# A change to a kernel

A Trainium2 kernel in raw Bass. Each change is traced through the code before it is run; then its result is given, and at the end why.

## The inputs

From the reference program:

~~~python
D_MODEL = 1024
BATCH = 1
SEQ = 256
DEPTH = 2
N_META = 16
CHUNK = 128
RET_HEADS = 8
RET_DK = D_MODEL // (2 * RET_HEADS)
RET_DV = 2 * RET_DK
SB_HEADS = 8
SB_DH = D_MODEL // (2 * SB_HEADS)
D_FF = ((8 * D_MODEL // 3 + 255) // 256) * 256
ROPE_BASE = 10000.0
EPS = 1e-6
COL_SIZES = [RET_HEADS * RET_DK, RET_HEADS * RET_DK, RET_HEADS * RET_DV, RET_HEADS * RET_DV,
             SB_HEADS * SB_DH, SB_HEADS * SB_DH, SB_HEADS * SB_DH, D_MODEL, D_MODEL]
D_IN = int(sum(COL_SIZES))
SPLITS = [int(s) for s in np.cumsum(COL_SIZES)[:-1]]
kernel_name = "hybrid_retention_stickbreaking_macaron"
_drawn_inputs = setup_inputs
def setup_inputs(seed: int = 0) -> dict:
    key = jax.random.key(seed)
    ks = jax.random.split(key, 20)
    f32 = jnp.float32
    def w(k, shape, fan_in):
        return jax.random.normal(k, shape, f32) * fan_in ** -0.5
    def gain(k, shape):
        return 1.0 + 0.01 * jax.random.normal(k, shape, f32)
    return {
        "x": jax.random.normal(ks[0], (BATCH, SEQ, D_MODEL), f32),
        "meta": jax.random.normal(ks[1], (N_META, D_MODEL), f32),
        "ffn1_norm": gain(ks[2], (DEPTH, D_MODEL)),
        "ffn1_w_gu": w(ks[3], (DEPTH, D_MODEL, 2 * D_FF), D_MODEL),
        "ffn1_w_down": w(ks[4], (DEPTH, D_FF, D_MODEL), D_FF),
        "mix_norm": gain(ks[5], (DEPTH, D_MODEL)),
        "w_in": w(ks[6], (DEPTH, D_MODEL, D_IN), D_MODEL),
        "ret_gn": gain(ks[7], (DEPTH, RET_HEADS * RET_DV)),
        "w_ret_proj": w(ks[8], (DEPTH, RET_HEADS * RET_DV, D_MODEL), RET_HEADS * RET_DV),
        "w_sb_proj": w(ks[9], (DEPTH, SB_HEADS * SB_DH, D_MODEL), SB_HEADS * SB_DH),
        "w_out": w(ks[10], (DEPTH, D_MODEL, D_MODEL), D_MODEL),
        "ffn2_norm": gain(ks[11], (DEPTH, D_MODEL)),
        "ffn2_w_gu": w(ks[12], (DEPTH, D_MODEL, 2 * D_FF), D_MODEL),
        "ffn2_w_down": w(ks[13], (DEPTH, D_FF, D_MODEL), D_FF),
        "final_norm": gain(ks[14], (D_MODEL,)),
    }
def setup_inputs(seed=0):
    import zlib
    import numpy as np
    out = dict(_drawn_inputs(seed))
    spreads = {}
    factors = {'ffn1_norm': 7.91, 'mix_norm': 5.114, 'ret_gn': 8.0, 'ffn2_norm': 8.0, 'final_norm': 5.756}
    for name, (base, spread) in spreads.items():
        noise = np.random.default_rng([zlib.crc32(name.encode()), seed]).standard_normal(out[name].shape)
        drawn = base * np.exp(spread * noise) if base else spread * noise
        out[name] = __import__('jax').numpy.asarray(drawn.astype(out[name].dtype))
    for name, factor in factors.items():
        out[name] = (out[name] * factor).astype(out[name].dtype)
    return out
~~~

## The kernel

This version passes the check below. Parts that the changes do not touch are left out, as marked.

~~~python
from contextlib import ExitStack
import concourse.bass as bass
import numpy as np
from concourse import mybir
F32 = mybir.dt.float32
F32R = mybir.dt.float32r
ALU = mybir.AluOpType
ACT = mybir.ActivationFunctionType
P = 128
D = 1024
DEPTH = 2
N_META = 16
SEQ = 256
T = N_META + SEQ
HEADS = 8
DK = 64
DV = 128
D_FF = 2816
EPS = 1e-6
DC = D // P
FC = D_FF // P
ITERS = FC // 2
BLOCKS = 8
PIECE = BLOCKS * P
RING = 4
# ... lines 26 to 29 left out
SCORES = T + (T - P)
GU = 4 * ITERS
QUADS = 2
FFN = GU + QUADS * ITERS
# ... lines 34 to 38 left out
Y_STEPS = [(j, kind, pr, half) for j, (kind, pr) in enumerate(Y_UNITS) for half in range(2 if kind == "r" else 1)]
Y_BANKS = [0, 2, 4]
S_Y = 2 * U_Y
S_OUT = S_Y + len(Y_STEPS)
# ... lines 43 to 45 left out
PER_LAYER = 2 * FFN + MIX
UNITS = U_Y - U_V + len(Y_UNITS)
PAIRS = DC // 2
ADDS = PAIRS - 1
RET0, SB0 = 24, 37
RET_TAIL, SB_TAIL = 20, 36
# ... lines 52 to 58 stand in the diff
WARM = 5
STACKED = HEADS // 2
KEPT_MASKS = 3
OUT_TOK = [N_META, N_META + P]
C_COS, C_SIN, C_DECAY = 0, T, 2 * T
C_TAIL = C_DECAY + HEADS * T
C_ONES, C_IDENT, C_NEG, C_CUM, C_ALL, C_NEG_TAIL, C_CUM_TAIL, C_LAST = (P * i for i in range(8))
SQUARES = 8 * P
def trunk(nc, stream, h_in, gn_gains, tables, squares, h_out):
    with ExitStack() as ctx:
        def sb(name, shape, dt=F32):
            return ctx.enter_context(nc.sbuf_tensor(name, shape, dt))
        def sem(name):
            return ctx.enter_context(nc.semaphore(name))
        raw = sb("raw", [P, RING, PIECE])
        w_hi = sb("w_hi", [P, RING, PIECE], F32R)
        w_lo = sb("w_lo", [P, RING, PIECE], F32R)
        gain_h = sb("gain_h", [P, GAINS + DC * T])
        gain = gain_h[:, 0:GAINS].rearrange("p (n c) -> p n c", c=DC)
        h = gain_h[:, GAINS:].rearrange("p (c t) -> p c t", t=T)
        xh = sb("xh", [P, DC, T], F32R)
        xl = sb("xl", [P, DC, T], F32R)
        gh = sb("gh", [P, FC, T], F32R)
        gl = sb("gl", [P, FC, T], F32R)
        RET_C, SB_C, MERGE_C = 0, 8, 12
        qs = sb("qs", [P, 4, 2, T], F32R)
        rk = sb("rk", [P, 4 * T])
        rv_gb = sb("rv_gb", [P, DC * T])
        rv = rv_gb[:, 0:2 * D].rearrange("p (i f) -> p i f", i=2)
        rg = sb("rg", [P, DC, T])
# ... lines 89 to 116 left out
        ms = sb("ms", [P, T])
# ... lines 118 to 121 left out
        rs, rr = gv[:, 0, :], gv[:, 1, :]
        ssq_hi, ssq_lo = gh[:, FC - 1, :], gl[:, FC - 1, :]
        rs_hi, rs_lo = gh[:, MERGE_C, :], gl[:, MERGE_C, :]
        r_cos, r_sin = scl[:, 0, :], scl[:, 1, :]
        rn = xg[:, 1, 0, :]
        hg = rg[:, :, 0:SEQ]
        out_tok = rv[:, :, :]
        last_squares = act
        sa = ssq[:, :, :].rearrange("p a t -> p (a t)")[:, 0:SCORES]
# ... lines 131 to 140 left out
        bank = ctx.enter_context(nc.psum_tensor("bank", [P, 8, 512], F32))
        cos, sin = table[:, C_COS:C_COS + T], table[:, C_SIN:C_SIN + T]
        ones, ident = (square[:, c:c + P] for c in (C_ONES, C_IDENT))
# ... lines 144 to 189 left out
        raw_ready = [sem(f"raw_ready{i}") for i in range(RING)]
        hi_ready, lo_ready, piece_done = sem("hi_ready"), sem("lo_ready"), sem("piece_done")
        gn_gains_in, table_in, squares_in = sem("gn_gains_in"), sem("table_in"), sem("squares_in")
        raw_first, hi_first, lo_first, x_half = sem("raw_first"), sem("hi_first"), sem("lo_first"), sem("x_half")
        h_loaded = [sem(f"h_loaded{p}") for p in range(PAIRS)]
        pads_ready, masks_ready, out_stored = sem("pads_ready"), sem("masks_ready"), sem("out_stored")
        gained, last_half, last_sq, last_sum, sums_done = (sem("gained"), sem("last_half"), sem("last_sq"),
# ... lines 197 to 203 stand in the diff
        gate_scaled, gate_act, up_gated = sem("gate_scaled"), sem("gate_act"), sem("up_gated")
        g_val, gh_ready, g_ready = sem("g_val"), sem("gh_ready"), sem("g_ready")
        unit_evicted, swapped, rot_cos, rot_sin, rotated = sem("unit_evicted"), sem("swapped"), sem("rot_cos"), sem("rot_sin"), sem("rotated")
# ... lines 207 to 209 left out
        rs_ready, rs_split, ret_var = sem("rs_ready"), sem("rs_split"), sem("ret_var")
        ln_ready, rr_ready, rn_ready, gated, rh_ready, ret_ready = (sem("ln_ready"), sem("rr_ready"), sem("rn_ready"),
                                                                  sem("gated"), sem("rh_ready"), sem("ret_ready"))
        z_masked, z_done, sa_step, sp_made, sp_ready = sem("z_masked"), sem("z_done"), sem("sa_step"), sem("sp_made"), sem("sp_ready")
# ... lines 214 to 231 left out
        def _(sp_):
            def load(j, n):
                sp_.dma_start(raw[:, j, :], stream[n]).then_inc(raw_ready[j], 16)
            def load_h(p):
                c0, c1 = GAINS + 2 * p * T, GAINS + 2 * (p + 1) * T
                sp_.dma_start(gain_h[:, c0:c1], h_in[:, c0:c1]).then_inc(h_loaded[p], 16)
            sp_.dma_start(raw[:, 0, 0:HALF], stream[0, :, 0:HALF]).then_inc(raw_first, 16)
            sp_.dma_start(raw[:, 0, HALF:], stream[0, :, HALF:]).then_inc(raw_ready[0], 16)
# ... lines 240 to 244 left out
            sp_.dma_start(square[:, :], squares[:, 0:C_NEG]).then_inc(squares_in, 16)
            sp_.dma_start(staged, squares[:, C_NEG:SQUARES]).then_inc(squares_in, 16)
            for j in range(RING):
                sp_.wait_ge(lo_ready, j + 1)
                load(j, RING + j)
            sp_.dma_start(table[:, :], tables).then_inc(table_in, 16)
            sp_.dma_start(gn_gain[:, :, :], gn_gains).then_inc(gn_gains_in, 16)
            with sp_.Fori(2, DEPTH * PER_LAYER // RING) as i:
                for j in range(RING):
                    sp_.wait_ge(lo_ready, i * RING + (j - RING + 1))
# ... lines 255 to 264 stand in the diff
            pool.memset(eps[:, :], EPS).then_inc(pads_ready, 1)
            pool.memset(rqz_tail[:, :, :, :], 0.0).then_inc(pads_ready, 1)
            pool.memset(sqz_tail[:, :, :, :], 0.0).then_inc(pads_ready, 1)
            pool.memset(sv_cols[:, :, :, :], 0.0).then_inc(pads_ready, 1)
# ... lines 269 to 283 left out
            def place_tail_queries(dst, queries, placed):
                pool.wait_ge(pads_ready, 3)
                for i, f0 in enumerate((0, DK)):
                    mm = pool.tensor_copy(dst[f0:f0 + DK, :, i, :], all_pairs(queries)[f0:f0 + DK, :, TAIL0:T])
                mm.then_inc(placed, 1)
# ... lines 289 to 311 left out
        def _(eng):
            def raw_count(n, slot):
                return (n - slot) * (16 // RING) + 16
            def split_hi(n, slot, first=False):
                if not first:
                    eng.wait_ge(piece_done, n - (RING - 1))
                eng.wait_ge(raw_ready[slot], raw_count(n, slot))
                eng.activation(w_hi[:, slot, :], raw[:, slot, :], ACT.Copy).then_inc(hi_ready, 1)
# ... lines 320 to 346 left out
            def ffn(l, f):
                fi = l * 2 + f
                off = 0 if f == 0 else FFN + MIX
                base = l * PER_LAYER + off
# ... lines 351 to 355 left out
                def hidden_hi(it):
                    eng.wait_ge(g_val, fi * ITERS + it + 1)
                    eng.activation(gh[:, bass.ds(it * 2, 2), q0:T], gv[:, :, q0:T], ACT.Copy).then_inc(gh_ready, 1)
                for j in range(4):
# ... lines 360 to 364 left out
                    split_hi(base + (j + RING), (off + j) % RING)
                silu(0)
                hidden_hi(0)
                with eng.Fori(1, ITERS) as it:
                    for j in range(4):
                        split_hi(base + it * 4 + (j + RING), (off + j) % RING)
# ... lines 371 to 374 left out
                for q in range(QUADS):
                    for c in range(ITERS):
# ... lines 377 to 379 left out
                        if not last or s + RING < FFN:
                            split_hi(base + (s + RING), (off + s) % RING)
            def rounded_output(l, hd, qf):
                f0 = DK * (hd % 2)
                eng.wait_ge(sbo_joined, l * HEADS + (hd + 1))
                eng.activation(gh[f0:f0 + DK, SB_C + hd // 2, qf:T], bank[f0:f0 + DK, 7, qf:T], ACT.Copy).then_inc(sbh_ready, 1)
            def mixer(l):
                base = l * PER_LAYER + FFN
                qf = first_query(l)
# ... lines 389 to 395 stand in the diff
                        squares_hi(l * 3 + 1, 0)
                    if s == 2:
                        rms(l * 3 + 1, 0)
                    if s == 2 * U_V:
                        eng.preload_act_table_set("silu_and_others")
                    if s % 2 and u < U_V:
# ... lines 402 to 404 left out
                        for q in range(4):
                            a, b = 32 * q, 32 * (q ^ 1)
                            eng.activation(crossed[u % 2][b:b + 32, :, q0:T], bank[a:a + 32, unit_banks(u):unit_banks(u) + 2, q0:T],
                                           ACT.Copy).then_inc(swapped, 1)
                    k = s // 2 - 1 - U_SV
                    if s % 2 == 0 and 0 <= k < 2:
                        eng.wait_ge(v_turned, l * 6 + (4 + k + 1))
                        if k == 0:
                            eng.activation(sv[:, :, :], bank[:, 6, :].rearrange("p (i f) -> p i f", i=2), ACT.Copy).then_inc(v_ready, 1)
                        else:
                            for m in range(2):
                                eng.activation(value_part(m, False), turned_values(m), ACT.Copy).then_inc(sv_hi, 1)
                            eng.activation(sv_tail[:, :], bank[:, 7, 3 * P:4 * P], ACT.Copy).then_inc(sv_tail_ready, 1)
# ... lines 418 to 421 left out
                    if s == RET_TAIL + 2:
                        eng.wait_ge(ret_tail_o, l + 1)
                        eng.activation(ro_tail[:, :], bank[:, 5, P:2 * P], ACT.Copy).then_inc(ro_tail_ready, 1)
                    if s == RET0:
                        eng.preload_act_table_set("natural_log_exp_and_others")
                    if s == SB_TAIL:
                        eng.wait_ge(z_tail_done, l + 1)
                        eng.activation(sa_tail, bank[:, 7, 0:P], ACT.Abs).then_inc(sa_tail_step, 1)
                        eng.wait_ge(sa_tail_step, 3 * l + 1)
                        eng.activation(sa_tail, sa_tail, ACT.Exp, scale=-1.0).then_inc(sa_tail_step, 1)
                        eng.wait_ge(sa_tail_step, 3 * l + 2)
                        eng.activation(sa_tail, sa_tail, ACT.Ln, bias=1.0).then_inc(sa_tail_step, 1)
                    if s == SB_TAIL + 2:
                        eng.wait_ge(sums_tail_ready, l + 1)
                        eng.activation(weight_tail[:, :], bank[:, 7, 0:P], ACT.Exp).then_inc(pa_tail_ready, 1)
                    if s == SB_TAIL + 3:
                        eng.wait_ge(sbo_tail_done, l + 1)
                        eng.activation(so_tail[:, :], bank[:, 7, 2 * P:3 * P], ACT.Copy).then_inc(so_tail_ready, 1)
                    hd = (s - RET0 - 3) // 2
# ... lines 441 to 446 stand in the diff
                        eng.activation(ro[:, qf:T], bank[:, 5, qf:T], ACT.Copy).then_inc(ro_ready, 1)
                        eng.activation(rs[:, qf:T], bank[:, 5, qf:T], ACT.Square).then_inc(rs_ready, 1)
                        eng.activation(rs_hi[:, qf:T], bank[:, 5, qf:T], ACT.Square).then_inc(rs_ready, 1)
                    hd = (s - RET0 - 2) // 2
                    if (s - RET0) % 2 == 0 and 0 <= hd < HEADS:
                        eng.wait_ge(ret_var, l * HEADS + (hd + 1))
# ... lines 453 to 467 stand in the diff
                            rounded_output(l, hd, qf)
                        else:
                            f0 = DK * (hd % 2)
                            eng.wait_ge(sbo_done, l * HEADS + (hd + 1))
                            eng.activation(so_low[f0:f0 + DK, qf:T], bank[DK - f0:2 * DK - f0, 7, qf:T], ACT.Copy).then_inc(so_low_ready, 1)
                    hd = (s - SB0 - 1) // 2
                    if (s - SB0) % 2 == 1 and 0 <= hd < HEADS:
                        eng.wait_ge(cum_done, l * HEADS + (hd + 1))
                        eng.activation(pa[:, qf:], bank[:, 6, qf:SCORES], ACT.Exp).then_inc(pa_ready, 1)
                        if hd >= STACKED:
                            eng.activation(pa_hi[:, qf:], bank[:, 6, qf:SCORES], ACT.Exp).then_inc(pa_hi_ready, 1)
                        if KEPT_MASKS - 1 <= hd < HEADS - 1:
# ... lines 480 to 484 left out
                            eng.activation(bank[:, 6, qf:SCORES], z_mask[:, qf:], ACT.Copy).then_inc(z_masked, 1)
                    hd = (s - SB0 - 3) // 2
                    if (s - SB0) % 2 == 1 and STACKED <= hd < HEADS:
                        rounded_output(l, hd, qf)
                    k = s - (SB0 + 2 * HEADS)
# ... lines 490 to 494 left out
                    if S_Y <= s < S_OUT and Y_STEPS[s - S_Y][1] == "s":
# ... lines 496 to 498 left out
                        eng.activation(gh[:, c:c + 2, qf:T], ga[:, 2 * k:2 * k + 2, qf:T], ACT.Copy).then_inc(yh_ready, 1)
                    if s == S_OUT - 1:
                        eng.preload_act_table_set("sqrt_and_others")
                    for branch, keys, queries in ((0, rk, sk), (1, sk, rk)):
                        for unit in range(2):
# ... lines 504 to 519 left out
                            if s == Q_HI[branch][unit]:
# ... lines 521 to 525 left out
                                for i, f0 in enumerate((0, DK)):
                                    eng.activation(qs[f0:f0 + DK, 2 * unit:2 * unit + 2, i, qf:T],
                                                   pair_of(queries, 2 * unit)[f0:f0 + DK, :, qf:T], ACT.Copy).then_inc(q_hi, 1)
# ... lines 529 to 532 left out
            for p in range(2):
                c0, c1 = (GAINS + 2 * p * T if p else 0), GAINS + 2 * (p + 1) * T
                eng.dma_start(gain_h[:, c0:c1], h_in[:, c0:c1]).then_inc(h_loaded[p], 16)
            eng.preload_act_table_set("sqrt_and_others")
            eng.wait_ge(raw_first, 16)
            eng.activation(w_hi[:, 0, 0:HALF], raw[:, 0, 0:HALF], ACT.Copy).then_inc(hi_first, 1)
# ... lines 539 to 541 left out
            eng.activation(w_hi[:, 0, HALF:], raw[:, 0, HALF:], ACT.Copy).then_inc(hi_ready, 1)
            eng.wait_ge(h_loaded[1], 16)
            hi_of_h(0, 1, 0)
            split_hi(1, 1, first=True)
# ... lines 546 to 549 left out
            split_hi(2, 2, first=True)
            squares_of_h(0, 0, 0)
            squares_of_h(0, 1, 0)
            split_hi(3, 3, first=True)
            squares_of_h(0, 2, 0)
            squares_of_h(0, 3, 0)
            eng.wait_ge(pads_ready, 1)
# ... lines 557 to 567 stand in the diff
            def split_lo(n, slot):
                eng.wait_ge(hi_ready, n + 1)
                eng.tensor_tensor(w_lo[:, slot, :], raw[:, slot, :], w_hi[:, slot, :].bitcast(F32),
                                  ALU.subtract).then_inc(lo_ready, 1)
            def lo_of_chunk(rnd, c, q0, done):
                eng.wait_ge(xh_ready, rnd * DC + (c + 1))
                eng.scalar_tensor_tensor(xl[:, c, q0:T], h[:, c, q0:T], gain[:, rnd, c:c + 1], xh[:, c, q0:T].bitcast(F32),
                                         ALU.mult, ALU.subtract).then_inc(done, 1)
# ... lines 576 to 578 left out
            def squares_lo(rnd, q0):
                eng.wait_ge(ssq_hi_ready, rnd)
                eng.tensor_tensor(ssq_lo[:, q0:T], ssq[:, 0, q0:T], ssq_hi[:, q0:T].bitcast(F32), ALU.subtract).then_inc(ssq_split, 1)
            def norm_factor(rnd, q0, b):
                eng.wait_ge(ssum_done, rnd + 1)
                eng.tensor_scalar(ms[:, q0:T], bank[:, b, q0:T], 1.0 / DC, EPS, ALU.mult, ALU.add).then_inc(ms_ready, 1)
                eng.wait_ge(rms_ready, rnd + 1)
                eng.reciprocal(r[:, q0:T], r[:, q0:T]).then_inc(r_ready, 1)
            def update_h(rnd, p, b, factor, q0, final=False):
                c = 2 * p
                eng.scalar_tensor_tensor(h[:, c:c + 2, q0:T], pair(b, q0), factor, h[:, c:c + 2, q0:T],
                                         ALU.mult, ALU.add).then_inc(h_new, 1)
# ... lines 591 to 596 left out
            def gain_of(rnd, c):
                eng.tensor_scalar(hg[:, c, :], h[:, c, N_META:T], gain[:, rnd, c:c + 1], None, ALU.mult).then_inc(gained, 1)
            def last_pair(rnd, n):
                for i, c in enumerate((DC - 2, DC - 1)):
# ... lines 601 to 608 left out
            def constants_in():
# ... lines 610 to 614 left out
                for c in (0, T):
                    mm = eng.tensor_copy(z_mask[:, c:c + P], staged[:, 0:P])
                mm.then_inc(masks_ready, 1)
            def ffn(l, f):
                fi = l * 2 + f
                off = 0 if f == 0 else FFN + MIX
                base = l * PER_LAYER + off
# ... lines 622 to 675 left out
            def mixer(l):
                base = l * PER_LAYER + FFN
# ... lines 678 to 680 left out
                def times_cos(u):
# ... lines 682 to 685 left out
                    eng.tensor_tensor(upright[u % 2][:, :, q0:T], pair(unit_banks(u), q0), twice(r_cos, q0), ALU.mult).then_inc(rot_cos, 1)
                def rotate(k):
                    q0 = first_kept(k, qf)
                    tk, uk = crossed[k % 2], upright[k % 2]
                    eng.tensor_tensor(tk[:, :, q0:T], tk[:, :, q0:T], twice(r_sin, q0), ALU.mult).then_inc(rot_sin, 1)
# ... lines 691 to 694 left out
                for s in range(MIX):
# ... lines 696 to 698 left out
                    if s == 3:
                        norm_factor(l * 3 + 1, 0, MIX_SUM_BANK)
                        eng.wait_ge(r_ready, l * 3 + 2)
                        eng.tensor_tensor(r_cos, cos, r[:, :], ALU.mult).then_inc(r_rotary, 1)
                        eng.tensor_tensor(r_sin, sin, r[:, :], ALU.mult).then_inc(r_rotary, 1)
# ... lines 704 to 708 left out
                    hd = (s - RET0 - 3) // 2
                    if (s - RET0) % 2 == 1 and 0 <= hd < HEADS:
# ... lines 711 to 713 left out
                        eng.tensor_tensor(rn[:, qf:T], ro[:, qf:T], rr[:, qf:T], ALU.mult).then_inc(rn_ready, 1)
                        eng.wait_ge(rn_ready, l * HEADS + (hd + 1))
                        eng.wait_ge(rg_ready, l * PAIRS + (hd // 2 + 1))
                        eng.scalar_tensor_tensor(rn[:, qf:T], rn[:, qf:T], gn_gain[:, bass.ds(l, 1), hd], rg[:, hd, qf:T],
                                                 ALU.mult, ALU.mult).then_inc(gated, 1)
                    hd = (s - RET0 - 4) // 2
                    if (s - RET0) % 2 == 0 and 0 <= hd < HEADS:
# ... lines 721 to 730 stand in the diff
                            eng.scalar_tensor_tensor(whole_or_hi, bank[:, 7, 0:P], 0.0, sa_tail, ALU.max, ALU.add).then_inc(sp_tail_made, 1)
                        eng.wait_ge(sp_tail_made, 2 * l + 2)
                        eng.tensor_tensor(sp_tail_lo, sp_tail, sp_tail_hi.bitcast(F32), ALU.subtract).then_inc(sp_tail_ready, 1)
# ... lines 734 to 737 left out
                    hd = (s - SB0 - 3) // 2
                    if (s - SB0) % 2 == 1 and STACKED <= hd < HEADS:
                        eng.wait_ge(pa_hi_ready, l * STACKED + (hd - STACKED + 1))
                        eng.tensor_tensor(pa_lo[:, qf:], pa[:, qf:], pa_hi[:, qf:].bitcast(F32), ALU.subtract).then_inc(pa_split, 1)
                    hd = (s - SB0 - 1) // 2
                    if (s - SB0) % 2 == 1 and 0 <= hd < HEADS:
                        eng.wait_ge(sa_step, l * 3 * HEADS + 3 * (hd + 1))
                        eng.tensor_tensor(sa[3 * P // 4:P, SCORES - TAIL:], sa[3 * P // 4:P, SCORES - TAIL:],
                                          sums_tail[3 * P // 4:P, TAIL * hd:TAIL * hd + TAIL], ALU.add).then_inc(sa_joined, 1)
                        eng.wait_ge(sa_joined, l * HEADS + (hd + 1))
                        for whole_or_hi in (sp, sp_hi):
                            eng.scalar_tensor_tensor(whole_or_hi[:, qf:], bank[:, 6, qf:SCORES], 0.0, sa[:, qf:],
# ... lines 750 to 756 stand in the diff
                        c, f0 = SB_C + hd // 2, DK * (hd % 2)
                        eng.tensor_tensor(gl[f0:f0 + DK, c, qf:T], bank[f0:f0 + DK, 7, qf:T],
                                          gh[f0:f0 + DK, c, qf:T].bitcast(F32), ALU.subtract).then_inc(sb_ready, 1)
                    if S_Y < s < S_OUT:
                        j, kind, k, half = Y_STEPS[s - S_Y - 1]
                        if kind == "r" and half:
                            eng.wait_ge(sig_ready, l * 2 * PAIRS + (2 * k + 2))
                            c = 2 * k
                            eng.tensor_tensor(ga[:, c:c + 2, qf:T], pair(Y_BANKS[j % 3], qf), ga[:, c:c + 2, qf:T],
                                              ALU.mult).then_inc(unit_evicted, 1)
                    def merged_lo(k):
                        c = MERGE_C + 2 * k
                        eng.wait_ge(yh_ready, l * PAIRS + (k + 1))
                        eng.tensor_tensor(gl[:, c:c + 2, qf:T], ga[:, 2 * k:2 * k + 2, qf:T],
                                          gh[:, c:c + 2, qf:T].bitcast(F32), ALU.subtract).then_inc(y_ready, 1)
                    if S_Y < s < S_OUT and Y_STEPS[s - S_Y - 1][1] == "s":
                        merged_lo(Y_STEPS[s - S_Y - 1][2])
                    eng.wait_ge(piece_done, base + (s + 1))
# ... lines 775 to 835 left out
                    hd = (s - RET0 - 1) // 2
                    if (s - RET0) % 2 == 1 and 0 <= hd < HEADS:
# ... lines 838 to 842 left out
                    hd = (s - SB0 - 3) // 2
                    if (s - SB0) % 2 == 1 and 0 <= hd < HEADS:
# ... lines 845 to 851 left out
                    for branch, keys, queries in ((0, rk, sk), (1, sk, rk)):
                        for unit in range(2):
                            if s == K_LO[branch][unit]:
                                eng.wait_ge(k_hi, l * 8 + 4 * branch + 2 * (unit + 1))
                                for i, f0 in enumerate((0, DK)):
                                    eng.tensor_tensor(stacks(gl, branch, unit, f0, i), keys_of(keys, unit, f0),
                                                      stacks(gh, branch, unit, f0, i).bitcast(F32), ALU.subtract).then_inc(k_lo, 1)
                            if s == Q_LO[branch][unit]:
                                eng.wait_ge(q_hi, l * 8 + 4 * branch + 2 * (unit + 1))
                                for i, f0 in enumerate((0, DK)):
                                    eng.tensor_tensor(qs[DK - f0:2 * DK - f0, 2 * unit:2 * unit + 2, i, qf:T],
                                                      pair_of(queries, 2 * unit)[f0:f0 + DK, :, qf:T],
# ... lines 864 to 870 stand in the diff
                        f0 = DK * (hd % 2)
                        eng.wait_ge(so_added, l * STACKED + (hd - STACKED + 1))
                        eng.wait_ge(so_low_ready, l * STACKED + (hd - STACKED + 1))
                        eng.tensor_tensor(bank[f0:f0 + DK, 7, qf:T], bank[f0:f0 + DK, 7, qf:T], so_low[f0:f0 + DK, qf:T],
                                          ALU.add).then_inc(sbo_joined, 1)
                    if s == 2 * (U_SV + 2):
                        eng.wait_ge(sv_hi, 2 * l + 2)
                        for m in range(2):
                            eng.tensor_tensor(value_part(m, True), turned_values(m), value_part(m, False).bitcast(F32),
                                              ALU.subtract).then_inc(sv_split, 1)
                    k = s // 2 - 1 - U_V
                    if s % 2 == 0 and 0 <= k < 4:
                        turned = bank[:, 4, :].rearrange("p (i m f) -> p i m f", i=2, m=2)
# ... lines 884 to 886 left out
                        eng.tensor_reduce(vsum[:, 0:2, :], turned, mybir.AxisListType.X, ALU.add).then_inc(v_summed, 1)
# ... lines 888 to 890 left out
                        eng.scalar_tensor_tensor(rv[:, 0:2, 256 * k:256 * k + 256].rearrange("p i (m f) -> p i m f", m=2),
                                                 vsum[:, 0:2, :].unsqueeze(3).to_broadcast([P, 2, 2, P]), -1.0 / DV, turned,
                                                 ALU.mult, ALU.add).then_inc(v_ready, 1)
                        if k == 3:
                            eng.wait_ge(v_summed, l * 5 + 5)
                            eng.scalar_tensor_tensor(rv_tail[:, :], vsum[:, 2, 0:1].to_broadcast([P, P]), -1.0 / DV,
                                                     bank[:, 5, 3 * P:4 * P], ALU.mult, ALU.add).then_inc(rv_tail_ready, 1)
                    hd = (s - RET0) // 2
                    if (s - RET0) % 2 == 0 and 0 <= hd < HEADS:
# ... lines 900 to 903 left out
                        eng.tensor_tensor(dec[:, qf:T], bank[:, 4, qf:T], table[:, c + qf:c + T], ALU.mult).then_inc(ret_decayed, 1)
                        eng.tensor_tensor(dec[:, T:SCORES], bank[:, 4, T:SCORES], table[:, c:c + T - P], ALU.mult).then_inc(ret_decayed, 1)
                    if s == RET_TAIL:
                        eng.wait_ge(ret_tail_scores, l + 1)
                        eng.tensor_tensor(weight_tail[:, :], bank[:, 5, 0:P], table[:, C_TAIL:C_TAIL + P],
                                          ALU.mult).then_inc(ret_tail_decayed, 1)
# ... lines 910 to 915 left out
            eng.tensor_tensor(w_lo[:, 0, 0:HALF], raw[:, 0, 0:HALF], w_hi[:, 0, 0:HALF].bitcast(F32),
                              ALU.subtract).then_inc(lo_first, 1)
# ... lines 918 to 921 left out
            eng.tensor_tensor(w_lo[:, 0, HALF:], raw[:, 0, HALF:], w_hi[:, 0, HALF:].bitcast(F32),
                              ALU.subtract).then_inc(lo_ready, 1)
# ... lines 924 to 926 left out
            eng.wait_ge(h_loaded[2], 16)
            lo_of_h(0, 2, 0)
            eng.wait_ge(h_loaded[3], 16)
            lo_of_h(0, 3, 0)
# ... lines 931 to 944 stand in the diff
            for i in range(WARM):
                pe.matmul(bank[:, 7, 0:SEQ], gv[:, 0, 0:P], gv[:, 0, 0:SEQ], start=True, stop=True)
            def in_passes(n, blocks, turns, waits):
                for part, bs, wait in waits:
                    wait()
                    for b in bs:
                        hi, lo, out, first, last = blocks[b]
                        wh, wl = w_hi[:, n, b * P:(b + 1) * P], w_lo[:, n, b * P:(b + 1) * P]
                        if part == "hi hi":
                            mm = pe.matmul(out, wh, hi, start=first, stop=False)
                        elif part == "lo hi":
                            mm = pe.matmul(out, wl, hi, start=False, stop=False)
                        else:
                            mm = pe.matmul(out, wh, lo, start=False, stop=last)
                mm.then_inc(piece_done, 1)
# ... lines 960 to 981 left out
            def use(n, slot, blocks, before=None):
                pe.wait_ge(lo_ready, n + 1)
                for b, (hi, lo, out, first, last) in enumerate(blocks):
# ... lines 985 to 990 left out
                    mm = pe.matmul(out, wl, hi, start=False, stop=last)
# ... lines 992 to 1015 left out
            def ffn(l, f):
                fi = l * 2 + f
                off = 0 if f == 0 else FFN + MIX
                base = l * PER_LAYER + off
# ... lines 1020 to 1050 left out
                for q in range(QUADS):
                    if q:
                        pe.wait_ge(up_gated, fi * ITERS + ITERS)
                    for c in range(ITERS):
# ... lines 1055 to 1062 left out
                        if q0 and s == FFN - 1:
                            last_piece(base + s, (off + s) % RING, q0)
                            break
                        use(base + s, (off + s) % RING,
                            [(gh[:, k, q0:T], gl[:, k, q0:T], bank[:, down_banks(f, q) + m, q0:T], first, last)
                             for k, m, first, last in blocks])
            def last_piece(n, slot, q0):
                pe.wait_ge(lo_ready, n + 1)
                for m in range(2):
                    for k in range(4):
# ... lines 1073 to 1077 left out
                        mm = pe.matmul(out, wl, hi, start=False, stop=(k == 3))
                    mm.then_inc(last_half if m == 0 else piece_done, 1)
                    if m == 0:
                        turn_rows(0, 0)
                        turn_rows(1, 0)
# ... lines 1083 to 1089 stand in the diff
                    for j, (t0, _) in enumerate(TILES):
                        mm = pe.transpose(bank[:, b, 256 * j + P * m:256 * j + P * m + P], scl[:, m, t0:t0 + P], ident)
                if cols is not None:
                    mm = pe.transpose(bank[:, b + 1, 3 * P:4 * P], cols, ident)
                mm.then_inc(v_turned, 1)
            def mixer(l):
                base = l * PER_LAYER + FFN
                rnd = l * 3 + 1
                qf = first_query(l)
                def piece(s, blocks, before=None):
                    use(base + s, (FFN + s) % RING, blocks, before)
                def subtract_sums(hd):
                    pe.wait_ge(sp_ready, l * HEADS + (hd + 1))
                    for part in (sp_hi, sp_lo):
                        pe.matmul(bank[:, 6, qf:SCORES], cum_r, part[:, qf:], start=False, stop=True, skip_group_check=True)
                        mm = pe.matmul(bank[:, 6, P:T], allneg_r, part[:, T:SCORES], start=False, stop=True, skip_group_check=True)
                    mm.then_inc(cum_done, 1)
                def scores(b, branch, hd):
                    chunk = stack_chunk(branch, hd)
                    for i, (t0, _) in enumerate(TILES):
                        q = max(t0, qf)
                        c = SEG[i] + q - t0
                        for g in (gh, gl):
                            mm = pe.matmul(bank[:, b, c:c + T - q], g[:, chunk, t0:t0 + P], qs[:, hd // 2, hd % 2, q:T],
                                           start=((branch == 0 or hd < KEPT_MASKS) and i == 0 and g is gh), stop=True, skip_group_check=True)
                    return mm
                def tail_scores(b, queries):
                    for c in range(4):
                        mm = pe.matmul(bank[:, b, 2 * TAIL * c:2 * TAIL * (c + 1)].rearrange("p (i q) -> p i q", i=2),
                                       key_tail[:, P * c:P * (c + 1)], queries[:, c, :, :], start=(c == 0), stop=True, skip_group_check=True)
                    return mm
                first_unit(rnd, lambda half, before: piece(half, k_half(xh, xl, half, unit_banks(0), qf), before), False)
                for s in range(2, MIX):
# ... lines 1123 to 1141 left out
                    elif s < S_OUT:
                        j, kind, k, half = Y_STEPS[s - S_Y]
# ... lines 1144 to 1153 left out
                    else:
                        p, half = (s - S_OUT) // 2, s % 2
# ... lines 1156 to 1183 left out
                    if (s - RET0) % 2 == 1 and 0 <= hd < HEADS:
# ... lines 1185 to 1189 left out
                        for i, (t0, _) in enumerate(TILES):
                            q = max(t0, qf)
                            c = SEG[i] + q - t0
                            mm = pe.matmul(bank[:, 5, q:T], rv[:, i, hd * DV:(hd + 1) * DV],
# ... lines 1194 to 1208 left out
                    if (s - SB0) % 2 == 1 and 0 <= hd < HEADS:
# ... lines 1210 to 1217 left out
                        for part in (pa_hi, pa_lo) if hd >= STACKED else ():
                            for i, (t0, _) in enumerate(TILES):
                                q = max(t0, qf)
                                c = SEG[i] + q - t0
                                mm = pe.matmul(bank[:, 7, q:T], sv_parts[:, i, hd - STACKED, :, :].rearrange("p a f -> p (a f)"),
                                               part[:, c:c + T - q], start=(part is pa_hi and i == 0), stop=(part is pa_lo and i == 1))
                        for i, (t0, _) in enumerate(TILES if hd < STACKED else ()):
                            q = max(t0, qf)
                            c = SEG[i] + q - t0
                            mm = pe.matmul(bank[:, 7, q:T], sv[:, i, hd // 2 * P:(hd // 2 + 1) * P],
# ... lines 1228 to 1230 left out
                    if (s - SB0) % 2 == 0 and 0 <= hd < HEADS:
# ... lines 1232 to 1238 left out
                        mm = scores(6, 1, hd)
                        if hd < KEPT_MASKS:
                            mm = pe.matmul(strided_pair(0, T, P), ident_r[:, :],
# ... lines 1242 to 1251 left out
                    if s == SB_TAIL + 1:
                        pe.wait_ge(sp_tail_ready, l + 1)
                        for part in (sp_tail_hi, sp_tail_lo):
                            pe.matmul(bank[:, 7, 0:P], cum_tail_r, part, start=False, stop=True, skip_group_check=True)
                            mm = pe.matmul(bank[:, 7, P:2 * P], last_r, part, start=False, stop=True, skip_group_check=True)
# ... lines 1257 to 1267 left out
            for k, part in enumerate((last_squares[:, 0, :], ssq[:, 0, :], last_squares[:, 1, :])):
# ... lines 1269 to 1272 left out
                for i, t in enumerate(OUT_TOK):
                    mm = pe.matmul(bank[:, 4, i:i + 1], part[:, t:t + P], ones[:, 0:1], start=(k == 0 and i == 0),
# ... lines 1275 to 1281 left out
        for half in range(halves):
# ... lines 1283 to 1315 left out
    for hd in range(HEADS):
# ... lines 1317 to 1349 left out
~~~

## The check

Each version is built for the chip and then run in the instruction-level simulator with its race detector on. The run must end, and the outputs must be finite and agree with the reference within bounds. A version can fail by a data race, a semaphore race, a deadlock, NaN or inf, wrong values, a read of memory that it has not written, or a refusal by the build. The simulator fills memory that was never written with NaN and refuses most reads of bytes that still belong to an earlier tile. The race detector takes semaphore waits and drains, with what follows from them, as order. Queue order serves between TensorE's matmuls and transposes, except in the row-tile case below; on another engine it does not order a compute instruction's write after an earlier compute instruction's read, whatever the distance. It also counts as data races, when nothing orders them, two engines on one PSUM bank and 32-partition quadrant, reads included; two matmuls from different row tiles of one tiling mode into one bank and quadrant; and two Pool instructions in which different Q7 cores both read or both write the same 16 partitions, the cores being counted from each operand's start partition. A wait on an engine's compute instruction covers its earlier compute instructions. Most reads of SBUF or PSUM bytes last written under another tensor's name are refused, padding included.

## Change 1, to the kernel above

~~~diff
--- before.py
+++ after.py
@@ -52,7 +52,8 @@
 K_HI, K_HI_TURNED = [(10, 12), (26, 28)], [(11, 13), (30, 32)]
 K_LO, K_LO_TURNED = [(14, 16), (28, 30)], [(16, 18), (36, 38)]
 Q_HI, Q_LO = [(14, 15), (34, 40)], [(18, 20), (36, 42)]
-SCORED = range(SB0, SB0 + 2 * HEADS, 2)
+LATE_HI = range(SB0 + 6, SB0 + 2 * HEADS, 2)
+LATE_LO = range(SB0 + 6, SB0 + 2 * HEADS + 1, 2)
 NEG = -2.0 ** 100
 GAINS = (3 * DEPTH + 1) * DC
 HALF = PIECE // 2
@@ -197,7 +198,7 @@
                                                            sem("last_sum"), sem("sums_done"))
         turned, tok_ms, tok_rms, tok_r, out_ready = (sem("turned"), sem("tok_ms"), sem("tok_rms"), sem("tok_r"),
                                                      sem("out_ready"))
-        out_halves = sem("out_halves")
+        out_halves, out_moved = sem("out_halves"), sem("out_moved")
         h_new, xh_ready, x_ready = sem("h_new"), sem("xh_ready"), sem("x_ready")
         sq_ready, ssq_added, ssq_joined, ssq_hi_ready, ssq_split, ssum_done = sem("sq_ready"), sem("ssq_added"), sem("ssq_joined"), sem("ssq_hi_ready"), sem("ssq_split"), sem("ssum_done")
         ms_ready, rms_ready, r_ready = sem("ms_ready"), sem("rms_ready"), sem("r_ready")
@@ -255,10 +256,10 @@
                     load(j, i * RING + j)
             sp_.wait_ge(out_ready, 1)
             sp_.dma_start(h_out[0:P, 0:4 * P], out_tok[:, 0, 0:4 * P]).then_inc(out_stored, 16)
+            sp_.wait_ge(out_ready, 2)
+            sp_.dma_start(h_out[P:2 * P, 0:4 * P], out_tok[:, 1, 0:4 * P]).then_inc(out_stored, 16)
             sp_.wait_ge(out_halves, 1)
             sp_.dma_start(h_out[0:P, 4 * P:], out_tok[:, 0, 4 * P:]).then_inc(out_stored, 16)
-            sp_.wait_ge(out_ready, 2)
-            sp_.dma_start(h_out[P:2 * P, 0:4 * P], out_tok[:, 1, 0:4 * P]).then_inc(out_stored, 16)
             sp_.wait_ge(out_stored, 16 * 4)
         @block.gpsimd
         def _(pool):
@@ -389,7 +390,7 @@
                 for s in range(MIX):
                     if s >= S_OUT and s % 2:
                         take_h(l * 3 + 2, (s - S_OUT) // 2, qf)
-                    if s not in SCORED:
+                    if s not in LATE_HI:
                         split_hi(base + (s + RING), (FFN + s) % RING)
                     u = s // 2
                     if s == 1:
@@ -441,6 +442,16 @@
                     if (s - RET0) % 2 == 1 and 0 <= hd < HEADS:
                         eng.wait_ge(gated, l * HEADS + (hd + 1))
                         eng.activation(gh[:, RET_C + hd, qf:T], rn[:, qf:T], ACT.Copy).then_inc(rh_ready, 1)
+                    hd = (s - SB0) // 2
+                    if (s - SB0) % 2 == 0 and 0 <= hd < HEADS:
+                        eng.wait_ge(z_done, l * HEADS + (hd + 1))
+                        eng.activation(sa[:, qf:], bank[:, 6, qf:SCORES], ACT.Abs).then_inc(sa_step, 1)
+                        eng.wait_ge(sa_step, l * 3 * HEADS + (3 * hd + 1))
+                        eng.activation(sa[:, qf:], sa[:, qf:], ACT.Exp, scale=-1.0).then_inc(sa_step, 1)
+                        eng.wait_ge(sa_step, l * 3 * HEADS + (3 * hd + 2))
+                        eng.activation(sa[:, qf:], sa[:, qf:], ACT.Ln, bias=1.0).then_inc(sa_step, 1)
+                        if s in LATE_HI:
+                            split_hi(base + (s + RING), (FFN + s) % RING)
                     hd = (s - RET0 - 1) // 2
                     if (s - RET0) % 2 == 1 and 0 <= hd < HEADS:
                         eng.wait_ge(ret_o_joined, l * HEADS + (hd + 1))
@@ -453,15 +464,6 @@
                         eng.activation(rr[:, qf:T], bank[:, 5, qf:T], ACT.Ln, bias=eps[:, 0:1]).then_inc(ln_ready, 1)
                         eng.wait_ge(ln_ready, l * HEADS + (hd + 1))
                         eng.activation(rr[:, qf:T], rr[:, qf:T], ACT.Exp, scale=-0.5).then_inc(rr_ready, 1)
-                    hd = (s - SB0) // 2
-                    if (s - SB0) % 2 == 0 and 0 <= hd < HEADS:
-                        eng.wait_ge(z_done, l * HEADS + (hd + 1))
-                        eng.activation(sa[:, qf:], bank[:, 6, qf:SCORES], ACT.Abs).then_inc(sa_step, 1)
-                        eng.wait_ge(sa_step, l * 3 * HEADS + (3 * hd + 1))
-                        eng.activation(sa[:, qf:], sa[:, qf:], ACT.Exp, scale=-1.0).then_inc(sa_step, 1)
-                        eng.wait_ge(sa_step, l * 3 * HEADS + (3 * hd + 2))
-                        eng.activation(sa[:, qf:], sa[:, qf:], ACT.Ln, bias=1.0).then_inc(sa_step, 1)
-                        split_hi(base + (s + RING), (FFN + s) % RING)
                     hd = (s - SB0 - 3) // 2
                     if (s - SB0) % 2 == 1 and 0 <= hd < HEADS:
                         if hd < STACKED:
@@ -557,11 +559,12 @@
             layers(layer)
             eng.wait_ge(tok_ms, 1)
             eng.activation(r[:, 0:2], ms[:, 0:2], ACT.Sqrt).then_inc(tok_rms, 1)
-            for i in range(2):
+            for i, c1 in enumerate((DC * P, 6 * P)):
                 eng.wait_ge(tok_r, 1)
                 eng.wait_ge(turned, 3 + i)
-                eng.activation(out_tok[:, i, 4 * P:], bank[:, 2 * i + 1, :], ACT.Copy, scale=ms[:, i:i + 1]).then_inc(out_halves, 1)
+                eng.activation(out_tok[:, i, 4 * P:c1], bank[:, 2 * i + 1, 0:c1 - 4 * P], ACT.Copy, scale=ms[:, i:i + 1]).then_inc(out_halves, 1)
             eng.wait_ge(out_halves, 2)
+            eng.wait_ge(out_ready, 3)
             eng.dma_start(h_out[P:2 * P, 4 * P:], out_tok[:, 1, 4 * P:]).then_inc(out_stored, 16)
         @block.vector
         def _(eng):
@@ -721,10 +724,6 @@
                         eng.wait_ge(rh_ready, l * HEADS + (hd + 1))
                         eng.tensor_tensor(gl[:, RET_C + hd, qf:T], rn[:, qf:T], gh[:, RET_C + hd, qf:T].bitcast(F32),
                                           ALU.subtract).then_inc(ret_ready, 1)
-                    hd = (s - RET0 - 2) // 2
-                    if (s - RET0) % 2 == 0 and 0 <= hd < HEADS:
-                        eng.wait_ge(rs_ready, l * 2 * HEADS + 2 * (hd + 1))
-                        eng.tensor_tensor(rs_lo[:, qf:T], rs[:, qf:T], rs_hi[:, qf:T].bitcast(F32), ALU.subtract).then_inc(rs_split, 1)
                     if s == SB_TAIL + 1:
                         eng.wait_ge(sa_tail_step, 3 * l + 3)
                         for whole_or_hi in (sp_tail, sp_tail_hi):
@@ -750,7 +749,12 @@
                                                      ALU.max, ALU.add).then_inc(sp_made, 1)
                         eng.wait_ge(sp_made, l * 2 * HEADS + 2 * (hd + 1))
                         eng.tensor_tensor(sp_lo[:, qf:], sp[:, qf:], sp_hi[:, qf:].bitcast(F32), ALU.subtract).then_inc(sp_ready, 1)
+                    if s - 1 in LATE_LO:
                         split_lo(base + (s - 1 + RING), (FFN + s - 1) % RING)
+                    hd = (s - RET0 - 2) // 2
+                    if (s - RET0) % 2 == 0 and 0 <= hd < HEADS:
+                        eng.wait_ge(rs_ready, l * 2 * HEADS + 2 * (hd + 1))
+                        eng.tensor_tensor(rs_lo[:, qf:T], rs[:, qf:T], rs_hi[:, qf:T].bitcast(F32), ALU.subtract).then_inc(rs_split, 1)
                     hd = (s - SB0 - 4) // 2
                     if (s - SB0) % 2 == 0 and 0 <= hd < HEADS:
                         eng.wait_ge(sbh_ready, l * HEADS + (hd + 1))
@@ -864,7 +868,7 @@
                                                       qs[f0:f0 + DK, 2 * unit:2 * unit + 2, i, qf:T].bitcast(F32),
                                                       ALU.subtract).then_inc(q_ready, 1)
                     for n in [] if s == MIX - 2 else [s - 1, s] if s == MIX - 1 else [s]:
-                        if n not in SCORED:
+                        if n not in LATE_LO:
                             split_lo(base + (n + RING), (FFN + n) % RING)
                     hd = (s - SB0 - 3) // 2
                     if (s - SB0) % 2 == 1 and STACKED <= hd < HEADS:
@@ -931,14 +935,19 @@
             split_lo(2, 2)
             split_lo(3, 3)
             layers(layer)
+            for i in range(2):
+                eng.wait_ge(turned, 1 + i)
+                eng.tensor_copy(out_tok[:, i, 0:4 * P], bank[:, 2 * i, :]).then_inc(out_moved, 1)
             eng.wait_ge(sums_done, 1)
             eng.tensor_scalar(ms[:, 0:2], bank[:, 4, 0:2], 1.0 / DC, EPS, ALU.mult, ALU.add).then_inc(tok_ms, 1)
             eng.wait_ge(tok_rms, 1)
             eng.reciprocal(ms[:, 0:2], r[:, 0:2]).then_inc(tok_r, 1)
+            eng.wait_ge(tok_r, 1)
+            eng.wait_ge(out_moved, 2)
             for i in range(2):
-                eng.wait_ge(tok_r, 1)
-                eng.wait_ge(turned, 1 + i)
-                eng.tensor_scalar(out_tok[:, i, 0:4 * P], bank[:, 2 * i, :], ms[:, i:i + 1], None, ALU.mult).then_inc(out_ready, 1)
+                eng.tensor_scalar(out_tok[:, i, 0:4 * P], out_tok[:, i, 0:4 * P], ms[:, i:i + 1], None, ALU.mult).then_inc(out_ready, 1)
+            eng.wait_ge(turned, 4)
+            eng.tensor_scalar(out_tok[:, 1, 6 * P:], bank[:, 5, 0:2 * P], ms[:, 1:2], None, ALU.mult).then_inc(out_ready, 1)
         @block.tensor
         def _(pe):
             pe.wait_ge(g_ready, 1)
@@ -1083,7 +1092,8 @@
             def turn_rows(i, half):
                 pe.wait_ge(gained, 4 * half + 4)
                 for c in range(4 * half, 4 * half + 4):
-                    mm = pe.transpose(bank[:, 2 * i + half, P * (c % 4):P * (c % 4) + P], hg[:, c, P * i:P * i + P], ident)
+                    b, k = (5, c - 6) if i and c > 5 else (2 * i + half, c % 4)
+                    mm = pe.transpose(bank[:, b, P * k:P * k + P], hg[:, c, P * i:P * i + P], ident)
                 mm.then_inc(turned, 1)
             def turn_values(b, cols):
                 for m in range(2):
~~~

### Trace

Step 1. The hunks in order:
- SCORED (37, 39 … 51) becomes LATE_HI = 43, 45 … 51 and LATE_LO = 43, 45 … 53.
- A semaphore out_moved is added.
- SyncE stores row block 1, first half, before row block 0, second half.
- ScalarE tests LATE_HI for the early `split_hi`.
- ScalarE's Abs/Exp/Ln block moves ahead of the `ret_o_joined` block, and its `split_hi` becomes conditional.
- At the end ScalarE copies bank 1 whole but only bank 3 columns 0:256. Its DMA also waits for out_ready 3.
- VectorE's rs_lo subtraction moves behind the sp block. The early `split_lo` leaves that block's condition.
- The late `split_lo` tests LATE_LO.
- VectorE copies banks 0 and 2 to out_tok early, scales them in place later, and takes 256 columns from bank 5.
- `turn_rows` puts chunks 6 and 7 of row block 1 in bank 5.

Step 2. Is each hi piece split once and in order? At s = 37, 39, 41 the split is now at the head of the step, and at 42 likewise. At 43 it is inside the scoring block, where (43-37)//2 = 3 < 8, and at 44 it is at the head. At 51, hd = 7, still inside. At 53 it is at the head, since 53 is not in LATE_HI. The sequence has no gap or repeat, so `hi_ready` counts stay in order.

Step 3. Is each lo piece split once?
- s = 41 splits at the end of its own step, and 42 also.
- At 43 the late test skips. At 44 the early line has s - 1 = 43 and splits it, then the late line splits 44.
- At 52 piece 51 is taken early and 52 late. 53 is skipped. At 54, s - 1 = 53 is split early, outside any head condition, then 54 late.
- s = 38, 40 and 42 no longer split s - 1, which is right, since 37, 39 and 41 were done already.

The SB blocks run past step 54, so MIX exceeds 54. Order holds.

Step 4. Can the new split positions deadlock? `split_hi(base + s + 4)` waits for piece_done base + s + 1, which is piece s. TensorE issues piece s ahead of its scores in the step. The lo split of 53 waits only for `hi_ready` from ScalarE step 53, and TensorE first needs that piece at step 57. ScalarE's split of 43 follows z_done for head 3, which TensorE gives at step 43, while the piece is used at 47. Nothing circular appears.

Step 5. Could slot reuse race? A w_hi write waits for piece_done of the piece four before. That piece was used after `lo_ready`, so VectorE's read of the old w_hi was finished too. The w_lo write waits on `hi_ready`, which stands behind the same piece_done. SyncE refills raw only after `lo_ready`. All three edges survive.

Step 6. Does Abs before `ret_o_joined` make a cycle at 37 and 39? ScalarE at 37 waits z_done 1. TensorE's order is piece 37, the retention output to bank 5, then scores in bank 6. The squares that ScalarE makes at 37 feed VectorE's rs_lo at 38, hence later work than z at 37. At 39 the scores need bank 6 back, which depends on pa, made by ScalarE at 38. ScalarE at 38 waits ret_var 7. That needs rs_split 7 from VectorE step 38, now behind sa_step 3, and ScalarE gave that at 37. The chain runs forward. Some TensorE waits in these steps are left out. The visible producers all lie earlier.

Step 7. What of the rs buffers after the swap? rs is gv plane 0, and rs_lo and rs_hi are chunk 12 of gl and gh. Before ScalarE rewrites rs for head 7 at 39, it waited at 38 for ret_var 7. ret_var comes after TensorE's use of rs_lo, itself behind rs_split, so VectorE's read is complete. The next rs_lo write waits `rs_ready` 16, which follows that same ret_var, so TensorE's old read is done. Moving rs_lo behind sp does not cut these.

Step 8. Can Abs overwrite sa too early? sa is the first 416 columns of ssq's 544. VectorE reads head hd-1's sa in the sp block before sp_made. TensorE waits `sp_ready` in `subtract_sums` before cum_done, and cum_done precedes the next head's scores, so z_done carries that read. For head 0 the earlier ssq users include those of the norm round near step 3. ro is still protected: the `gated` wait remains ahead of the ro write. Head numbers are reassigned before each moved block. Lines 734-737 are left out, so their use of hd cannot be inspected.

Step 9. Does a removed order matter? `lo_ready` for s = 37, 39, 41 now comes before the sp work of step s + 1. TensorE uses those pieces at 41, 43, 45, and before then waits `sp_ready` itself, so nothing rested on the later increment alone. The 53 split came later than before and covers more. The earlier `hi_ready` stood in for no visible read of ro or sa, since those have rs_ready and sa_step.

Step 10. Follow the transposes. (0,0) goes to bank 0, (1,0) to bank 2, (0,1) to bank 1. (1,1) has c = 4, 5 into bank 3 columns 0:256, and c = 6, 7 give (5, 0) and (5, 1), bank 5 columns 0:256. One increment per call makes turned 4. ScalarE writes out_tok[1] 512:768 from bank 3, and VectorE writes 768:1024 from bank 5. Together the 1024 columns are complete, with no overlap.

Step 11. Is bank 5 free? `turn_rows(1, 1)` waits gained 8. The last quad's transposes into 0 and 2 run inside `last_piece`, which points to chunks 4 to 7 in banks 4 to 7. `down_banks` itself is left out. hg chunk 5 is made from h after `update_h` read its bank, so gained 8 carries that read. The token sums use bank 4, a different bank, so a transpose in bank 5 clears no sum bits: the Trainium skill's PSUM page limits the cleared region to one bank. VectorE waits `turned` 4 before reading bank 5, while ScalarE reads 1 and 3. No bank is shared by two engines at once.

Step 12. Is the early copy safe? It waits turned 1 and 2, both issued after last_half and needing only gained 4, which VectorE produced inside layers. TensorE writes banks 0 and 2 no more in the visible tail. out_tok is rv; its retention readers ended in layer 1's mixer. VectorE then waits tok_r 1 and out_moved 2 before the in-place scale, so the same-engine read-after-write, which the Trainium skill's VectorE page calls unsafe without a wait, is closed by `eng.wait_ge(out_moved, 2)`. An fp32 copy and scale of PSUM data is legal on VectorE.

Step 13. Stores: out_ready 1 releases block 0's first half and 2 block 1's first half. out_halves 1 releases block 0's second half. ScalarE's DMA waits out_halves 2 and out_ready 3, covering both writers of block 1's second half. Four stores give 64, matching `16 * 4`. The three VectorE increments come in order on one queue.

Step 14. No fault was found. The riskiest new access is the transpose into bank 5 and its VectorE read, closed by the gained 8 wait and `eng.wait_ge(turned, 4)`. Residual risk lies in left-out lines: aliases of sp and gb, TensorE's waits near steps 37 to 39, and `down_banks`. The forecast is a pass.

Verdict before the run: it passes the check (chance of passing: 85 in 100).

### Result

The version passed the check. It also gave the right result on a Trainium2 chip.

## Why change 1 passed

A near version failed with a data race:

~~~text
PsumBankConflict: PSUM bank conflict (core 0): DVE READ(bank) and the earlier Activation READ(bank) both use PSUM bank 3, partitions 0-31, and nothing orders them: the earlier instruction is Activation instruction #940 and engine DVE is only synchronized with Activation instructions through #938.
Prior Instruction I-1959 : ACT Activation wait:S[turned]>=4 out=[dt.float32@rv_gb_set+1536:[[2176, 128], [1, 256]]] in=[dt.float32@bank_set+1536:[[4096, 128], [1, 256]], 0, dt.float32@ms_set+1:[[272, 128], [1, 1]], 0] func=ActivationFunctionType.Copy  update:S[out_halves]++1
[cut]
~~~

From that version to this one:

~~~diff
--- before.py
+++ after.py
@@ -948,5 +948,5 @@
                 eng.tensor_scalar(out_tok[:, i, 0:4 * P], out_tok[:, i, 0:4 * P], ms[:, i:i + 1], None, ALU.mult).then_inc(out_ready, 1)
             eng.wait_ge(turned, 4)
-            eng.tensor_scalar(out_tok[:, 1, 6 * P:], bank[:, 3, 2 * P:], ms[:, 1:2], None, ALU.mult).then_inc(out_ready, 1)
+            eng.tensor_scalar(out_tok[:, 1, 6 * P:], bank[:, 5, 0:2 * P], ms[:, 1:2], None, ALU.mult).then_inc(out_ready, 1)
         @block.tensor
         def _(pe):
@@ -1093,5 +1093,6 @@
                 pe.wait_ge(gained, 4 * half + 4)
                 for c in range(4 * half, 4 * half + 4):
-                    mm = pe.transpose(bank[:, 2 * i + half, P * (c % 4):P * (c % 4) + P], hg[:, c, P * i:P * i + P], ident)
+                    b, k = (5, c - 6) if i and c > 5 else (2 * i + half, c % 4)
+                    mm = pe.transpose(bank[:, b, P * k:P * k + P], hg[:, c, P * i:P * i + P], ident)
                 mm.then_inc(turned, 1)
             def turn_values(b, cols):
~~~

The place most likely to break was the end of the output, where ScalarE and VectorE now share the second half of row block 1. Both wait for `turned` 4 and nothing orders one against the other.

The Trainium skill's PSUM page makes a bank × quadrant the unit of collision, reads against reads included, even at disjoint columns. In the near version VectorE read `bank[:, 3, 2 * P:]` while ScalarE read columns 0:256 of bank 3. The message names that bank, both reads, and the Activation that waits `turned` 4 (#940). It says DVE is synchronized with Activation only through #938.

This version keeps them apart with `b, k = (5, c - 6) if i and c > 5 else (2 * i + half, c % 4)`. Chunks 6 and 7 of row block 1 go to bank 5, and VectorE reads `bank[:, 5, 0:2 * P]` there, while ScalarE keeps bank 3. `eng.wait_ge(turned, 4)` orders the read after the transposes. The transposes themselves wait for `gained` 8 before they write bank 5. The ScalarE DMA waits `out_halves` 2 and `out_ready` 3, so both writers of that half are done before the store.

The trace in hindsight. Steps 10 and 11 decided it: 4 + 2 + 2 chunks land in banks 1, 3 and 5, and "ScalarE reads 1 and 3" while VectorE reads 5. 

Step 8's "ssq's 544" rests on a shape that is left out. Steps 6, 7 and 11 rest partly on unprinted TensorE lines and `down_banks`. Step 12 reasons about `rv` readers, while the `gb` users of `rv_gb` are unprinted. The passing run settles these doubts for the checker, and the chip gave the right result, though a chip run does not prove that every ordering edge exists.

To carry over. When a PSUM read is split between ScalarE and VectorE by columns and both wait on the same producer count, check that the two halves lie in different banks or quadrants, or that a wait orders one read after the other, because two reads of one bank and quadrant also collide when nothing orders them.
